# A change to a kernel

A Trainium2 kernel in raw Bass. Each change is traced through the code before it is run; then its result is given, and at the end why.

## The inputs

From the reference program:

~~~python
D_MODEL = 1024
BATCH = 1
SEQ = 256
DEPTH = 2
HEAD_DIM = 64
MIX_WIDTH = D_MODEL
N_HEADS_A = (MIX_WIDTH // 2) // (2 * HEAD_DIM)
DV_A = 2 * HEAD_DIM
N_HEADS_B = (MIX_WIDTH // 2) // HEAD_DIM
DILATED_PATTERNS = ((128, 1), (512, 4), (2048, 16))
N_HEADS_C = (MIX_WIDTH // 2) // HEAD_DIM
MOBA_BLOCK = 256
MOBA_TOPK = 3
MOBA_Q_CHUNK = 16
N_HEADS_D = (MIX_WIDTH // 2) // HEAD_DIM
FORGET_BIAS_INIT = 4.0
Q_BLOCK = 128
NUM_BUCKETS = 32
MAX_DISTANCE = 128
N_BIAS_HEADS = max(N_HEADS_A + N_HEADS_B, N_HEADS_C)
D_FF = -(-8 * D_MODEL // (3 * 256)) * 256
LN_EPS = 1e-5
DEEPNORM_ALPHA = (2 * DEPTH) ** 0.25
DEEPNORM_BETA = (8 * DEPTH) ** -0.25
ATTN_SCALE = HEAD_DIM ** -0.5
AB_SIZES = [N_HEADS_A * 2 * HEAD_DIM, N_HEADS_A * 2 * HEAD_DIM, N_HEADS_A * DV_A,
            N_HEADS_B * HEAD_DIM, N_HEADS_B * HEAD_DIM, N_HEADS_B * HEAD_DIM]
CD_SIZES = [N_HEADS_C * HEAD_DIM] * 3 + [N_HEADS_D * HEAD_DIM] * 3 + [N_HEADS_D]
IN_AB = sum(AB_SIZES)
def setup_inputs(seed=0):
    out = dict(first_inputs(seed))
    for name, value in second_inputs(seed + 1).items():
        if name != "x":
            out[name + "_2"] = value
    return out
def setup_inputs(seed=0):
    import zlib
    import numpy as np
    out = dict(_drawn_inputs(seed))
    spreads = {}
    factors = {'b_ada': 2.987,
     'diff_subln_g': 8.0,
     'forget_b': 24.696,
     'ssd_conv_b_2': 3.359,
     's5_a_re_2': 64.0,
     's5_b_re_2': 2.892,
     's5_b_im_2': 2.887,
     's5_c_re_2': 2.883,
     's5_c_im_2': 2.886,
     's5_b_glu_2': 8.0,
     'attn_q_norm_2': 8.0,
     'attn_k_norm_2': 8.0,
     'attn_rel_bias_2': 8.0,
     'pool_scale_2': 3.12}
    for name, (base, spread) in spreads.items():
        noise = np.random.default_rng([zlib.crc32(name.encode()), seed]).standard_normal(out[name].shape)
        drawn = base * np.exp(spread * noise) if base else spread * noise
        out[name] = jnp.asarray(drawn.astype(out[name].dtype))
    for name, factor in factors.items():
        out[name] = (out[name] * factor).astype(out[name].dtype)
    return out
~~~

## The kernel

This version passes the check below. Parts that the changes do not touch are left out, as marked.

~~~python
from contextlib import ExitStack
import numpy as np
import concourse.bass as bass
from concourse import mybir
F32 = mybir.dt.float32
F32R = mybir.dt.float32r
BF16 = mybir.dt.bfloat16
ACT = mybir.ActivationFunctionType
ALU = mybir.AluOpType
AX = mybir.AxisListType
P = 128
T = 256
TT = T // P
D = 1024
KC = D // P
FF = 2816
UC = 256
FC = FF // UC
# ... lines 19 to 24 stand in the diff
LAMBDA_INIT = 0.2
LN_EPS, RMS_EPS = 1e-5, 1e-6
NEG = -1.0e30
TOEP = 384
_PHASES = [("ab", 12), ("o_ab", 4), ("ff0", 33), ("cd", 12), ("o_cd", 4), ("ff1", 33), ("f1a", 33), ("even", 8),
# ... lines 30 to 35 left out
PROJ = {"ab": 0, "cd": 12, "even": 24, "odd": 32}
# ... lines 37 to 41 left out
C_FF1, C_MIX, C_FF2, C_CONVB, C_CONVW, C_SSDN, C_GLUB, C_PSCALE, C_S5D, C_SUBLN, C_QN, C_KN = (
    0, 16, 32, 48, 56, 88, 92, 96, 100, 104, 105, 106)
NCOL = 107
# ... lines 45 to 59 left out
    add = np.stack([causal] * 4 + [dilated] * 8 + [causal] * 8).astype(np.float32)
# ... lines 61 to 66 left out
def build_program(nc, a, out):
    ctx = ExitStack()
    with ctx:
        def sb(name, shape, dt=F32):
            return ctx.enter_context(nc.sbuf_tensor("s_" + name, shape, dt))
        def sem(name):
            return ctx.enter_context(nc.semaphore(name))
        bank = [ctx.enter_context(nc.psum_tensor(f"bank{i}", [P, 512], F32)) for i in range(8)]
# ... lines 75 to 78 left out
        t32 = sb("t32", [P, KC, T])
        hH = sb("hH", [P, KC, T], F32R)
        hL = sb("hL", [P, KC, T], F32R)
        mix = sb("mix", [P, 10368])
        aH = sb("aH", [P, 2, T], F32R)
        aL = sb("aL", [P, 2, T], F32R)
        late = sb("late", [P, 10240])
        ident = sb("ident", [P, P])
        ones = sb("ones", [P, P])
        zeros = sb("zeros", [P, 640], BF16)
        cols = sb("cols", [P, NCOL])
        colC = sb("colC", [P, 48])
        adaC = sb("adaC", [P, 2, 32])
        flip = sb("flip", [P, P])
        lower = sb("lower", [P, P])
        upper = sb("upper", [P, P])
# ... lines 95 to 101 stand in the diff
        lnS = sb("lnS", [P, 4, 16])
        rowR = sb("rowR", [P, T])
        nat = t32[:].rearrange("p k t -> p (k t)").rearrange("p (a n) -> p a n", a=TT)
        def carve(region, at, *shape):
            size = int(np.prod(shape))
            v = region[:, at:at + size]
            if len(shape) == 2:
                return v.rearrange("p (a b) -> p a b", a=shape[0])
            if len(shape) == 3:
                return v.rearrange("p (a b c) -> p a b c", a=shape[0], b=shape[1])
            return v
# ... lines 113 to 115 left out
        bias = carve(mix, 6144, 12, T)
# ... lines 117 to 128 left out
        gate1 = sb("gate1", [P, 2, D])
# ... lines 130 to 133 left out
        proj_evac = sem("proj_evac")
# ... lines 135 to 140 left out
        ssq_ready, diag_ready, row_mm, row_ready, g_scaled, u_scaled = (
            sem(n) for n in ("ssq_ready", "diag_ready", "row_mm", "row_ready", "g_scaled", "u_scaled"))
# ... lines 143 to 147 left out
        v_step, a_step, g_step, p_step = sem("v_step"), sem("a_step"), sem("g_step"), sem("p_step")
        setup_in, toep_out, toep_in, out_done = (sem(s) for s in ("setup_in", "toep_out", "toep_in", "out_done"))
        events = {}
        def ev(name):
            if name not in events:
                events[name] = sem("e_" + name)
            return events[name]
# ... lines 155 to 190 left out
        RMS = {n: i for i, n in enumerate(["f1a", "even", "f2a", "f1b", "odd", "f2b"])}
# ... lines 192 to 213 left out
        ROW_AT = {n: 0 if n in RFFN else T for n in RMS}
# ... lines 215 to 228 left out
        uT = carve(mix, 5144, 4, T)
        xsn = carve(mix, 6168, TT, 512)
        xdt = carve(mix, 7192, TT, 512)
        G = carve(mix, 8216, 2, 384)
        W = carve(mix, 8984, 2, 384)
# ... lines 234 to 252 stand in the diff
        wpool = carve(late, 3072, 4, P)
        sig = carve(mix, 0, 4, T)
        def head_bcast(h):
            return ident[0:8, h:h + 1].to_broadcast([8, P])
# ... lines 257 to 261 left out
        T32_ODD = {"ab": 0, "ff0": 2, "cd": 4, "ff1": 6, "f1a": 8, "even": 10}
        LN_TR = {0: "ff0", 1: "cd", 2: "ff1", 3: "f1a"}
        XPART = {n: i for i, n in enumerate(["even", "f2a", "f1b", "odd", "f2b"])}
        F8 = [late[0:8, 5632 + T * i:5632 + T * i + T] for i in range(4)]
        F8H, F8L = aH[0:8, 0, :], aL[0:8, 0, :]
        head_one = aH[0:8, 1, 0:8]
        sq8 = carve(late, 5632, TT, 512)
        rows_c = mix[0:8, SET + 2080:SET + 2208]
# ... lines 270 to 275 stand in the diff
                for i, src in enumerate((cumT, dtT)):
                    at = 16 * tt + 8 * i
                    last = pe.transpose(bank[2][:, at:at + 8], src[:, tt * P:tt * P + P], ident[0:8, 0:8])
            last.then_inc(ev("dtc_tr"), 1)
            pe.wait_ge(ev("xbc_silu"), 4)
            for tt in range(TT):
                for c in range(4):
                    last = pe.transpose(bank[tt][:, c * P:c * P + P], xbcT[:, c, tt * P:tt * P + P], ident[:])
            last.then_inc(ev("xs_tr"), 1)
            for g in range(2):
                B, C = xbcT[:, 4 + g, :], xbcT[:, 6 + g, :]
                mm(bank[3 + g][:, 0:T], B[:, 0:P], C, start=True, stop=True)
                mm(bank[3 + g][:, T:T + P], B[:, P:T], C[:, P:T], start=True, stop=True).then_inc(ev("g_mm"), 1)
            pe.wait_ge(ev("xsn_ready"), 1)
            for s in range(9):
                if s < 8:
                    if s >= 2:
                        pe.wait_ge(ev("arg_done"), s - 1)
                    mm(bank[5 + s % 2][:, 0:T], head_bcast(s), cumT, start=True, stop=True).then_inc(ev("bc_ready"), 1)
                if s >= 1:
                    h = s - 1
                    pe.wait_ge(ev("w_done"), h + 1)
                    w, c = W[:, h % 2, :], slice(HD * h, HD * h + HD)
# ... lines 299 to 340 stand in the diff
            A(xsn[:, 1, :], bank[1][:], ACT.Copy).then_inc(ev("xsn_ready"), 1)
            act_e.wait_ge(ev("g_mm"), 2)
            A(G[:, 0, :], bank[3][:, 0:384], ACT.Copy)
            A(G[:, 1, :], bank[4][:, 0:384], ACT.Copy).then_inc(ev("g_ready"), 1)
# ... lines 345 to 359 stand in the diff
        def even_dve(dve, step, split_py, transposed, lower_part):
            TTn, TS, STT = dve.tensor_tensor, dve.tensor_scalar, dve.scalar_tensor_tensor
            u0, n0 = PROJ["even"], START["even"]
            step(dve.memset(xpad[:, :, 0:3], 0.0))
            def dt_logs():
                dve.wait_ge(ev("dt_mm"), 1)
                step(TTn(sp8[1], bank[7][0:8, 0:T], rowR[0:8, :], ALU.mult))
                step(TS(sp8[1], sp8[1], a8[:, 1:2], None, ALU.add))
                STT(sp8[0], sp8[1], -1.0, sp8[1], ALU.mult, ALU.min).then_inc(ev("dt_abs"), 1)
            def dt_cum():
                dve.wait_ge(ev("dt_ln"), 1)
                step(STT(dtT, sp8[1], 0.0, sp8[0], ALU.max, ALU.add))
                step(TS(sp8[2], dtT, small[0:8, 175:176], -1.0, ALU.mult, ALU.mult))
                dve.tensor_tensor_scan(cumT, ones[0:8, 0:1].to_broadcast([8, T]), sp8[2], 0.0, ALU.mult, ALU.add)\
                    .then_inc(ev("dt_cum"), 1)
            def evacuate(u):
# ... lines 376 to 378 left out
                dst = xpad[:, 2 * u - 4:2 * u - 2, 3:259] if u < 6 else uT[:, 2 * u - 12:2 * u - 10, :]
                TTn(dst, src, rowR[:].unsqueeze(1).to_broadcast([P, 2, T]), ALU.mult).then_inc(proj_evac, 1)
            def conv(u):
                dve.wait_ge(proj_evac, u0 + u + 1 + EVAC0)
# ... lines 383 to 393 left out
            for u in range(8):
# ... lines 395 to 399 left out
                if u == 2:
                    dt_logs()
                if 3 <= u <= 6:
# ... lines 403 to 408 stand in the diff
                step(TTn(xdt[:, tt, :].rearrange("p (h d) -> p h d", d=HD), xsn[:, tt, :].rearrange("p (h d) -> p h d", d=HD),
                         ccol[:, tt, 8:16].unsqueeze(2).to_broadcast([P, 8, HD]), ALU.mult))
            dve.wait_ge(ev("g_ready"), 1)
            for s in range(9):
                if s < 8:
# ... lines 414 to 417 left out
                    c0, c1 = ccol[:, 0, s:s + 1], ccol[:, 1, s:s + 1]
                    STT(w[:, 0:P], upper[:], c0, bc[:, 0:P], ALU.subtract, ALU.add)
                    TS(w[:, P:2 * P], bc[:, P:T], c0, None, ALU.subtract)
                    STT(w[:, 2 * P:3 * P], upper[:], c1, bc[:, P:T], ALU.subtract, ALU.add).then_inc(ev("arg_done"), 1)
# ... lines 422 to 427 left out
            for tt in range(TT):
# ... lines 429 to 433 left out
                step(TTn(xdt[:, tt, :], y, y, ALU.mult))
            dve.reduce_sum(hstat[:, 0, 0:4], xdt.rearrange("p a (g d) -> p (a g) d", g=2), AX.X).then_inc(ev("ssd_var"), 1)
            dve.wait_ge(ev("ssd_std"), 1)
            step(dve.reciprocal(hstd[:, 1, 0:4], hstd[:, 0, 0:4]))
            for tt in range(TT):
                y = nat[:, tt, 0:512].rearrange("p (g d) -> p g d", g=2)
# ... lines 440 to 472 stand in the diff
                if o % 2:
                    last.then_inc(t32_ready, 1)
            for g in (2, 3):
                lower_part(TR["o_even"], g)
        def odd_pe(pe, mm, transposed, attention):
            pe.wait_ge(proj_evac, PROJ["odd"] + 8 + EVAC0)
            for i, src in enumerate((qn, kn)):
                pe.wait_ge(ev("qk_norm"), i + 1)
                for c in range(4):
                    b = bank[2 * i + c // 2]
                    for tt in range(TT):
                        at = (c % 2) * T + tt * P
# ... lines 485 to 495 left out
        def odd_act(act_e, A, transposed, upper_part, attention):
            act_e.wait_ge(ev("qk_tr"), 1)
            for b in range(2):
                last = A(qT[:, 2 * b:2 * b + 2, :], bank[b][:].rearrange("p (c t) -> p c t", c=2), ACT.Copy,
                         scale=cols[:, C_QN:C_QN + 1])
# ... lines 501 to 504 left out
            for g in range(4):
                last = A(t32[:, 4 + g, :], bank[6 + g // 2][:, (g % 2) * T:(g % 2) * T + T], ACT.Copy,
                         scale=cols[:, C_PSCALE + g:C_PSCALE + g + 1])
# ... lines 508 to 511 left out
        def odd_dve(dve, step, split_py, transposed, lower_part, attention):
            TTn, TS = dve.tensor_tensor, dve.tensor_scalar
            def head_square(i, z):
                dve.wait_ge(proj_evac, PROJ["odd"] + 2 * i + 2 + EVAC0)
# ... lines 516 to 552 left out
        def pooling(pool, step):
            pool.wait_ge(proj_evac, PROJ["odd"] + 8 + EVAC0)
            src, at = uTo, 0
# ... lines 556 to 629 left out
        def _(pool):
# ... lines 631 to 660 left out
            pool.dma_start(bias[:, 0:12, :], toep_tile(0, 12)).then_inc(toep_in, 16)
# ... lines 662 to 667 left out
            def load_ln(l, n):
                pool.dma_start(lnv[:, 0, :], a["ln_g"][l, n:n + 1, :].to_broadcast([P, D])).then_inc(ln_loaded, 16)
                pool.dma_start(lnv[:, 1, :], a["ln_b"][l, n:n + 1, :].to_broadcast([P, D])).then_inc(ln_loaded, 16)
            for l in range(2):
                pool.wait_ge(nat_ready, 2 * TR[("o_ab", "o_cd")[l]] + 2)
                load_ln(l, 0)
                if l == 0:
                    pool.dma_start(bias[:, 0:8, :], toep_tile(12, 8)).then_inc(toep_in, 16)
# ... lines 676 to 681 left out
                    with pool.Fori(0, 2) as m:
                        with pool.Fori(0, 2) as j:
                            ada(1, 0, m * 3072 + j * 512 + 2048, (m * 2 + j) * 8 + 48)
            pool.wait_ge(ln_used, 4)
# ... lines 686 to 735 stand in the diff
            pool.wait_ge(flip_out, FLIP0["odd"] + 4)
            pool.memset(bias[0:64, 0:8, 192:256], NEG).then_inc(ev("band_mask"), 1)
            pooling(pool, step)
        @block.scalar
        def _(act_e):
            step = Chain(act_e, a_step)
            A = act_e.activation
            def split(slot, n, turn):
# ... lines 744 to 747 left out
                A(wH[:, slot, :], raw[:, slot, :], ACT.Copy).then_inc(hi_ready, 1)
            def split_py(n):
                split(n % RING, n, n // RING + 1)
            def ada_evac(slot, cnt, gdst=None, cdst=None, b=None):
                act_e.wait_ge(ada_mm[slot], cnt + 2)
                if gdst is not None:
                    A(gdst, bank[7][:], ACT.Copy, bias=1.0).then_inc(ada_out[slot], 1)
                else:
                    A(cdst, bank[b or (0, 3)[slot]][:, 0:4], ACT.Copy).then_inc(ada_out[slot], 1)
            def upper_part(name, g):
# ... lines 758 to 761 left out
                A(hH[:, 2 * g:2 * g + 2, :], t32[:, 2 * g:2 * g + 2, :], ACT.Copy).then_inc(th_ready, 1)
            def transposed(name, scale=None, offset=0.0, groups=4, direct=False):
                for g in range(groups):
                    if not direct:
                        if g % 2 == 0:
                            act_e.wait_ge(tr_done, TRD[name] + g + 2)
                            for c in (2 * g + 2, 2 * g + 3):
                                last = A(t32[:, c, :], bank[5 + g][:, (c % 2) * T:(c % 2) * T + T], ACT.Identity,
                                         scale=scale(c), bias=offset(c) if offset else 0.0)
# ... lines 771 to 774 left out
                    for c in (2 * g, 2 * g + 1):
                        last = A(hH[:, c, :], bank[4 + g][:, (c % 2) * T:(c % 2) * T + T], ACT.Copy,
                                 scale=scale(c) if scale else 1.0)
# ... lines 778 to 805 left out
            def attention(name):
                g0, heads = HEAD0[name], HEADS[name]
                def probs(g):
                    act_e.wait_ge(s_max, g + 1)
                    for tt, (lo, hi) in enumerate(((0, 128), (128, 384))):
                        last = A(sP[:, g % 3, lo:hi], sP[:, g % 3, lo:hi], ACT.Exp, scale=-1.0,
                                 bias=mx[:, g % 3, tt:tt + 1], accum_out=sums[:, g % 4, tt:tt + 1])
# ... lines 813 to 926 left out
            A(s5c[:, 9, :], s5c[:, 8, :], ACT.Sin, scale=0.5).then_inc(ev("s5_sin"), 1)
            A(s5c[:, 1, :], s5c[:, 8, :], ACT.Sin).then_inc(ev("s5_sin"), 1)
# ... lines 929 to 935 left out
            for l, (p, o, f) in enumerate((("ab", "o_ab", "ff0"), ("cd", "o_cd", "ff1"))):
                joined = lambda at, e: (lambda c: lnS[:, e, at + c:at + c + 1])
                if l == 1:
# ... lines 939 to 942 left out
                    A(F8[0], F8[0], ACT.Ln, bias=1.0).then_inc(ev("fd_ln"), 1)
                    act_e.wait_ge(ev("fd_cum"), 1)
                    A(head_one, ident[0:8, 0:8], ACT.Copy)
                    A(F8H, F8[3], ACT.Copy).then_inc(ev("forget_hi"), 1)
                qkv(p, l)
                attention(p)
                if l == 0:
                    act_e.wait_ge(ev("sub_var"), 1)
                    A(hstd[:, 0, 0:8], hstat[:, 0, 0:8], ACT.Sqrt, bias=eps_ln, scale=1.0 / P).then_inc(ev("sub_std"), 1)
# ... lines 952 to 963 left out
            for l, (f1, p, o, f2) in enumerate((("f1a", "even", "o_even", "f2a"), ("f1b", "odd", "o_odd", "f2b"))):
# ... lines 965 to 971 left out
                    square(f1, 1)
                else:
                    rms_turned(f1, gain(C_FF1), True)
# ... lines 975 to 984 stand in the diff
                    act_e.wait_ge(unit_used, n + USED0 + 1)
                    if u < (2, 6)[l]:
                        if u == 0:
                            act_e.wait_ge(diag_ready, 2 * RMS[p] + 2)
                        dst = (zn if l == 0 else (qn, kn, v)[u // 2])[:, :, 256 * (u % 2):256 * (u % 2) + 256]
                        for tt in range(TT):
                            last = A(dst[:, tt, :], bank[4 + u % 3][:, tt * UC:tt * UC + UC], ACT.Copy, scale=rstd[:, tt:tt + 1])
                        last.then_inc(proj_evac, 1)
                    if u == 0:
                        row_copy(p)
                    if l == 1 and u in (3, 5):
                        i = (u - 3) // 2
                        act_e.wait_ge(ev("qk_var"), i + 1)
                        A(hstd[:, i, :], hstat[:, i, :], ACT.Sqrt, bias=eps_rms, scale=1.0 / HD).then_inc(ev("qk_std"), 1)
                    if l == 0 and u == 3:
                        act_e.wait_ge(ev("dt_abs"), 1)
                        step(A(sp8[0], sp8[0], ACT.Exp))
# ... lines 1002 to 1008 stand in the diff
                for u in range(2):
                    split_py(START[o] + u + RING)
                rms_turned(f2, gain(C_FF2), True, early=START[o] + 2 + RING)
                ffn(f2)
        @block.vector
        def _(dve):
            step = Chain(dve, v_step)
            TTn, TS, STT = dve.tensor_tensor, dve.tensor_scalar, dve.scalar_tensor_tensor
            def split(slot, n):
# ... lines 1018 to 1020 left out
                TTn(wL[:, slot, :], raw[:, slot, :], wH[:, slot, :].bitcast(F32), ALU.subtract).then_inc(lo_ready, 1)
# ... lines 1022 to 1036 left out
            def lower_part(r, g):
                dve.wait_ge(th_ready, 4 * r + g + 1)
                TTn(hL[:, 2 * g:2 * g + 2, :], t32[:, 2 * g:2 * g + 2, :], hH[:, 2 * g:2 * g + 2, :].bitcast(F32),
                    ALU.subtract).then_inc(tl_ready, 1)
            def transposed(name, scale=None, offset=None, whole=True, groups=4, direct=False):
# ... lines 1042 to 1055 left out
                for g in range(groups):
# ... lines 1057 to 1060 left out
                    for c in (2 * g, 2 * g + 1):
                        src, dst = bank[4 + g][:, (c % 2) * T:(c % 2) * T + T], t32[:, c, :]
# ... lines 1063 to 1084 left out
            def attention(name):
                g0, heads = HEAD0[name], HEADS[name]
                nfox = [0]
                def maxima(i):
# ... lines 1089 to 1104 left out
                    for tt, (lo, hi, bb) in enumerate(((0, 128, b0), (128, 384, b1))):
                        last = dve.tensor_tensor_reduce(out=sP[:, g % 3, lo:hi], in0=bank[g % 3][:, lo:hi], in1=bb,
                                                        scale=-1.0, scalar=3.0e38, op0=ALU.add, op1=ALU.min,
                                                        accum_out=mx[:, g % 3, tt:tt + 1])
                    last.then_inc(s_max, 1)
                def normalise(i):
# ... lines 1111 to 1117 left out
                    for tt in range(TT):
                        src, dst = bank[5 + g % 2][:, tt * dv:tt * dv + dv], nat[:, tt, oc:oc + dv]
# ... lines 1120 to 1410 left out
        def _(pe):
# ... lines 1412 to 1474 left out
            def transposed(name, src, chunks=KC):
                for tt in range(TT):
# ... lines 1477 to 1480 left out
                    for k in range(chunks):
                        at = (k % 2) * T + tt * P
                        dst, piece = bank[4 + k // 2][:, at:at + P], src[:, tt, k * P:k * P + P]
# ... lines 1484 to 1488 left out
            def row_bc(name):
                pe.wait_ge(diag_ready, 2 * RMS[name] + 2)
                for tt in range(TT):
                    at = ROW_AT[name] + tt * P
# ... lines 1493 to 1603 left out
            pe.transpose(bank[0][:, 0:8], rows_c, ident[0:8, 0:8]).then_inc(ev("c_cols"), 1)
# ... lines 1605 to 1609 left out
            mm(bank[1][0:20, 0:TOEP], table, onehot, start=True, stop=True).then_inc(ev("toep_mm"), 1)
# ... lines 1611 to 1613 left out
            pe.transpose(bank[2][:, 128:176], rowC, ident[0:48, 0:48]).then_inc(ev("cols_tr"), 1)
            pe.wait_ge(ev("lam_row"), 1)
            mm(bank[2][:, 256:257], ones[0:1, :], lam[0:1, 5:6], start=True, stop=True).then_inc(ev("lam_col"), 1)
# ... lines 1617 to 1622 left out
            for l, (p, o, f) in enumerate((("ab", "o_ab", "ff0"), ("cd", "o_cd", "ff1"))):
# ... lines 1624 to 1630 left out
                pe.wait_ge(proj_evac, PROJ[p] + 12 + EVAC0)
# ... lines 1632 to 1645 left out
                ffn(f, with_ada=(l == 0))
            for l, (f1, p, o, f2) in enumerate((("f1a", "even", "o_even", "f2a"), ("f1b", "odd", "o_odd", "f2b"))):
                if l == 1:
                    flipped("odd", 48)
# ... lines 1650 to 1660 stand in the diff
                for u in range(8):
                    n, k = START[p] + u, PROJ[p] + u
                    pe.wait_ge(proj_evac, k + EVAC0 - 2)
                    (toks_unit if u < (2, 6)[l] else cols_unit)(n % RING, n, bank[4 + u % 3], p if u == 0 else None)
                    if u == 0:
                        if l == 0:
                            pe.wait_ge(t32_ready, T32["even"] + 2)
                            pe.wait_ge(t32_odd, T32_ODD["even"] + 2)
# ... lines 1669 to 1689 left out
~~~

## The check

Each version is built for the chip and then run in the instruction-level simulator with its race detector on. The run must end, and the outputs must be finite and agree with the reference within bounds. A version can fail by a data race, a semaphore race, a deadlock, NaN or inf, wrong values, a read of memory that it has not written, or a refusal by the build. The simulator fills memory that was never written with NaN and refuses most reads of bytes that still belong to an earlier tile.

## Change 1, to the kernel above

~~~diff
--- before.py
+++ after.py
@@ -19,6 +19,8 @@
 UNIT = 2048
 RING = 3
 HD = 64
+CHUNK = 4
+CHUNKS = T // CHUNK
 NUM_BUCKETS, MAX_DISTANCE = 32, 128
 ATTN_SCALE = HD ** -0.5
 ALPHA = 4 ** 0.25
@@ -95,7 +97,7 @@
         silc = sb("silc", [P, KC])
         wsmall = sb("wsmall", [P, 2, KC, 8])
         small = sb("small", [P, 512])
-        s5c = sb("s5c", [P, 12, 16])
+        s5c = sb("s5c", [P, 16, 16])
         poolc = sb("poolc", [P, 64])
         diag = sb("diag", [P, TT, P])
         lnC = sb("lnC", [P, 64])
@@ -234,19 +236,31 @@
         cumT = mix[0:8, 9752:10008]
         dtT = mix[0:8, 10008:10264]
         sp8 = [xsn[0:8, i, 0:T] for i in range(2)] + [xdt[0:8, i, 0:T] for i in range(2)]
-        BP = carve(mix, 8216, 2, 16, 32)
         Cpad = carve(mix, 9240, 2, 4, P)
-        RB = carve(late, 8192, 2, 4, P)
-        CT = carve(late, 9216, 2, 4, P)
-        cosT = carve(late, 0, 16, T)
-        sinT = carve(late, 4096, 16, T)
-        s5w = [carve(mix, 2560 * i, 5, 512) for i in range(2)]
-        yT = carve(mix, 6168, 4, T)
+        SD = carve(late, 0, 2, 16, P)
+        SO = carve(late, 4096, 2, 16, P)
+        cosT = carve(late, 8192, 16, CHUNKS)
+        sinT = carve(late, 9216, 16, CHUNKS)
+        turn5 = carve(late, 8192, 2, 1024)
+        CT0 = carve(mix, 6168, 2, 16, 32)
+        sot = [carve(mix, 7192 + 512 * i, 16, 32) for i in range(2)]
+        ML = gate1[:].rearrange("p a (n c) -> p (a n) c", c=P)
+        lag = t32[:, 2:4, :].rearrange("p a (b c) -> p (a b) c", c=P)
+        uR = carve(mix, 1024, 16, CHUNKS)
+        magT = carve(mix, 2048, 16, CHUNKS)
+        s5a = [carve(mix, at, 2, 512) for at in (0, 3072)]
+        s5d = [carve(mix, at, 2, 512) for at in (4096, 5120)]
+        s5p = [carve(mix, at, 2, 512) for at in (7192, 6168)]
+        yT = t32[:, 4:8, :]
         gl = carve(mix, 7192, 4, T)
         wglu = carve(mix, 8216, 4, 512)
         bbin = carve(mix, 2048, 2, 16, 16)
-        bbt = carve(mix, 2560, 2, 16, 16)
-        tabt = carve(mix, 3072, 2, 16, P)
+        bb = carve(mix, 2560, 2, 16, 16)
+        bbt = carve(mix, 3072, 2, 16, 16)
+        tabt = carve(mix, 3584, 2, 16, 32)
+        idq = small[:, 456:488]
+        def power(k):
+            return s5c[:, 3 + 2 * k, :], s5c[:, 4 + 2 * k, :]
         qn, kn = carve(mix, 1024, TT, 512), carve(mix, 3072, TT, 512)
         uTo = carve(mix, 8192, 4, T)
         pool_s = [carve(late, 1024 * i, 4, T) for i in range(3)]
@@ -270,6 +284,18 @@
         rowL = mix[0:64, SET + 2208:SET + 2336]
         def even_pe(pe, mm, transposed, attention):
             u0 = PROJ["even"]
+            pe.wait_ge(ev("so_ready"), 1)
+            pe.wait_ge(ev("sd_ready"), 1)
+            pe.wait_ge(ev("dt_abs"), 1)
+            pe.wait_ge(row_ready, RMS["even"] + 1)
+            for n in range(16):
+                m, q = n // 4, 32 * (n % 4)
+                for part, (lo, size) in enumerate(((0, 32), (32, 96))):
+                    for ri in range(2):
+                        rhs = CT0[:, ri, n, :] if part == 0 else SO[:, ri, n, 0:96]
+                        last = mm(bank[7][q:q + 32, m * P + lo:m * P + lo + size], SD[:, ri, n, 96:128], rhs,
+                                  start=(ri == 0), stop=(ri == 1))
+            last.then_inc(ev("lag_mm"), 1)
             pe.wait_ge(proj_evac, u0 + 8 + EVAC0)
             pe.wait_ge(ev("dt_cum"), 1)
             for tt in range(TT):
@@ -299,42 +325,60 @@
                     mm(bank[0][:, c], w[:, 0:P], xdt[:, 0, c], start=True, stop=True)
                     mm(bank[1][:, c], w[:, P:2 * P], xdt[:, 0, c], start=True, stop=False)
                     mm(bank[1][:, c], w[:, 2 * P:3 * P], xdt[:, 1, c], start=False, stop=True).then_inc(ev("y_mm"), 1)
+                if s < 8:
+                    if s == 0:
+                        pe.wait_ge(ev("lag_ready"), 1)
+                        pe.wait_ge(ev("lag_zero"), 1)
+                    else:
+                        pe.wait_ge(ev("sd_out"), s)
+                    for i in range(4):
+                        f = 4 * s + i
+                        last = pe.transpose(bank[7][:, i * P:i * P + P], SD[:, f // 16, f % 16, :], ident[:])
+                    last.then_inc(ev("sd_tr"), 1)
+            pe.wait_ge(ev("sd_out"), 8)
+            pe.wait_ge(ev("u_turned"), 1)
+            for h in range(2):
+                for n in range(8):
+                    for ri in range(2):
+                        last = mm(bank[(2, 6)[h] + ri][:, CHUNKS * n:CHUNKS * n + CHUNKS], SD[:, ri, 8 * h + n, :],
+                                  uR[:, 8 * h + n, :], start=True, stop=True)
+                last.then_inc(ev("s5_drive"), 1)
             transposed("o_even", nat, 4)
-            def drive(i):
-                if i >= 2:
-                    pe.wait_ge(ev("s5_state"), i - 1)
-                m, j = i // 4, 32 * (i % 4)
-                for ri in range(2):
-                    last = mm(bank[6 + i % 2][:, T * ri:T * ri + T], RB[j:j + 32, ri, m, :], uT[j:j + 32, m, :],
-                              start=True, stop=True)
-                last.then_inc(ev("s5_drive"), 1)
-            drive(0)
-            for i in range(16):
-                if i < 15:
-                    drive(i + 1)
-                m, j = i // 4, 32 * (i % 4)
-                pe.wait_ge(ev("s5_cos"), i + 1)
-                pe.wait_ge(ev("s5_sine"), i + 1)
-                if m >= 2 and j == 0:
-                    pe.wait_ge(ev("s5_y"), m - 1)
-                pc, ps = s5w[i % 2][:, 3, :], s5w[i % 2][:, 4, :]
-                for n, (ri, z) in enumerate(((0, pc[:, 0:T]), (0, ps[:, T:2 * T]), (1, ps[:, 0:T]), (1, pc[:, T:2 * T]))):
-                    last = mm(bank[2 + m % 2][j:j + 32, 0:T], CT[:, ri, m, j:j + 32], z, start=(n == 0), stop=(n == 3))
-                last.then_inc(ev("s5_used"), 1)
+            pe.wait_ge(ev("ssd_done"), 1)
+            pe.wait_ge(ev("local_ready"), 1)
+            for h in range(2):
+                pe.wait_ge(ev("s5_mine"), h + 1)
+                pe.wait_ge(ev("s5_lower"), h + 1)
+                for i in range(8):
+                    n, at = 8 * h + i, CHUNKS * i
+                    back = slice(CHUNKS * i, CHUNKS * i + CHUNKS - 1)
+                    mm(bank[h][:, at:at + CHUNKS], ML[:, n, :], uR[:, n, :], start=True, stop=False)
+                    for k, (ri, z) in enumerate(((0, s5p[h][:, 0, back]), (0, s5d[h][:, 1, back]),
+                                                 (1, s5p[h][:, 1, back]), (1, s5d[h][:, 0, back]))):
+                        last = mm(bank[h][:, at + 1:at + CHUNKS], SO[:, ri, n, :], z, start=False, stop=(k == 3))
+                last.then_inc(ev("s5_out"), 1)
             pe.wait_ge(ev("gelu_done"), 4)
             pe.wait_ge(ev("glu_in"), 16)
             for o in range(4):
                 if o >= 2:
                     pe.wait_ge(ev("sig_done"), o - 1)
                 for k in range(4):
-                    last = mm(bank[o % 2][:, 0:T], wglu[:, k, o * P:o * P + P], gl[:, k, :], start=(k == 0), stop=(k == 3))
+                    last = mm(bank[2 + o % 2][:, 0:T], wglu[:, k, o * P:o * P + P], gl[:, k, :], start=(k == 0), stop=(k == 3))
                 last.then_inc(ev("glu_mm"), 1)
-        def even_act(act_e, A, transposed, upper_part):
+        def y_back(op, h, j, copy):
+            for q in range(4):
+                dst = yT[32 * q:32 * q + 32, 2 * h:2 * h + 2, :].rearrange("p m (c j) -> p m c j", j=CHUNK)[:, :, :, j]
+                src = bank[h][32 * j:32 * j + 32, :].rearrange("p (m q c) -> p m q c", m=2, q=4)[:, :, q, :]
+                last = op(dst, src, ACT.Copy) if copy else op(dst, src)
+            return last
+        def even_act(act_e, A, step, transposed, upper_part):
             for k in range(4):
                 act_e.wait_ge(ev("conv_done"), k + 1)
                 xs = xbcT[:, 2 * k:2 * k + 2, :]
                 A(xs, xs, ACT.Silu).then_inc(ev("xbc_silu"), 1)
             A(zn, zn, ACT.Silu).then_inc(ev("z_silu"), 1)
+            act_e.wait_ge(ev("lag_mm"), 1)
+            A(lag[:, :, 32:P], bank[7][:].rearrange("p (m c) -> p m c", c=P)[:, :, 32:P], ACT.Copy).then_inc(ev("lag_ready"), 1)
             act_e.wait_ge(ev("dtc_ready"), 1)
             act_e.wait_ge(ev("xs_tr"), 1)
             A(xsn[:, 0, :], bank[0][:], ACT.Copy)
@@ -345,15 +389,30 @@
             for h in range(8):
                 act_e.wait_ge(ev("arg_done"), h + 1)
                 A(W[:, h % 2, :], W[:, h % 2, :], ACT.Exp).then_inc(ev("dec_done"), 1)
+                act_e.wait_ge(ev("sd_tr"), h + 1)
+                A(SD[:, h // 4, 4 * (h % 4):4 * (h % 4) + 4, :], bank[7][:].rearrange("p (n c) -> p n c", c=P), ACT.Copy)\
+                    .then_inc(ev("sd_out"), 1)
+                if h == 0:
+                    act_e.wait_ge(proj_evac, PROJ["even"] + 8 + EVAC0)
+                q = 32 * (h // 2)
+                for j in (2 * (h % 2), 2 * (h % 2) + 1):
+                    last = A(uR[32 * j:32 * j + 32].rearrange("p (m q) c -> p m q c", q=4)[:, :, h // 2, :],
+                             uT[q:q + 32].rearrange("p m (c j) -> p m c j", j=CHUNK)[:, :, :, j], ACT.Copy)
+            last.then_inc(ev("u_turned"), 1)
+            A(magT, s5c[:, 13, :].unsqueeze(2).to_broadcast([P, 16, CHUNKS]), ACT.Copy).then_inc(ev("mag_in"), 1)
             act_e.wait_ge(ev("ssd_var"), 1)
             A(hstd[:, 0, 0:4], hstat[:, 0, 0:4], ACT.Sqrt, bias=eps_rms, scale=1.0 / 256).then_inc(ev("ssd_std"), 1)
             transposed("o_even", lambda c: cols[:, C_SSDN + c:C_SSDN + c + 1], groups=2, direct=True)
-            for m in range(4):
-                act_e.wait_ge(ev("s5_y"), m + 1)
-                A(gl[:, m, :], yT[:, m, :], ACT.Gelu_apprx_tanh).then_inc(ev("gelu_done"), 1)
+            for h in range(2):
+                act_e.wait_ge(ev("s5_out"), h + 1)
+                step(y_back(A, h, 2, copy=True))
+                step(y_back(A, h, 3, copy=True))
+                act_e.wait_ge(ev("s5_y"), h + 1)
+                for m in (2 * h, 2 * h + 1):
+                    A(gl[:, m, :], yT[:, m, :], ACT.Gelu_apprx_tanh).then_inc(ev("gelu_done"), 1)
             for o in range(4):
                 act_e.wait_ge(ev("glu_mm"), o + 1)
-                A(sig[:, o, :], bank[o % 2][:, 0:T], ACT.Sigmoid, bias=cols[:, C_GLUB + o:C_GLUB + o + 1])\
+                A(sig[:, o, :], bank[2 + o % 2][:, 0:T], ACT.Sigmoid, bias=cols[:, C_GLUB + o:C_GLUB + o + 1])\
                     .then_inc(ev("sig_done"), 1)
             upper_part("o_even", 2)
             upper_part("o_even", 3)
@@ -403,6 +462,10 @@
                     conv(u - 1)
             dve.wait_ge(ev("dtc_tr"), 1)
             dve.tensor_copy(ccol, bank[2][:, 0:32].rearrange("p (a n) -> p a n", a=TT)).then_inc(ev("dtc_ready"), 1)
+            dve.wait_ge(ev("lag_mm"), 1)
+            for m in range(4):
+                last = STT(lag[:, m, 0:32], idq, cols[:, C_S5D + m:C_S5D + m + 1], bank[7][:, m * P:m * P + 32], ALU.mult, ALU.add)
+            last.then_inc(ev("lag_zero"), 1)
             dve.wait_ge(ev("dtc_ready"), 1)
             dve.wait_ge(ev("xsn_ready"), 1)
             for tt in range(TT):
@@ -440,33 +503,29 @@
                 TTn(y, y, hstd[:, 1, 2 * tt:2 * tt + 2].unsqueeze(2).to_broadcast([P, 2, 256]), ALU.mult).then_inc(nat_ready, 1)
             dve.wait_ge(nat_ready, 2 * TR["o_even"] + 2)
             dve.sem_inc(ev("ssd_done"), 1)
+            dve.wait_ge(ev("mag_in"), 1)
+            step(dve.memset(magT[:, :, 0:1], 0.0))
+            for h in range(2):
+                re, im = bank[(2, 6)[h]][:], bank[(3, 7)[h]][:]
+                c5, s5 = turn5[:, 0, 512 * h:512 * h + 512], turn5[:, 1, 512 * h:512 * h + 512]
+                z, w = s5a[h], s5d[h]
+                mag = magT.rearrange("p n c -> p (n c)")[:, 512 * h:512 * h + 512]
+                dve.wait_ge(ev("s5_drive"), h + 1)
+                TTn(z[:, 0, :], re, c5, ALU.mult)
+                TTn(w[:, 0, :], im, s5, ALU.mult)
+                TTn(z[:, 1, :], im, c5, ALU.mult)
+                step(TTn(w[:, 1, :], re, s5, ALU.mult))
+                TTn(z[:, 0, :], z[:, 0, :], w[:, 0, :], ALU.add)
+                step(TTn(z[:, 1, :], z[:, 1, :], w[:, 1, :], ALU.subtract))
+                dve.tensor_tensor_scan(z[:, 0, :], mag, z[:, 0, :], 0.0, ALU.mult, ALU.add).then_inc(ev("s5_lo"), 1)
+                step(dve.tensor_tensor_scan(z[:, 1, :], mag, z[:, 1, :], 0.0, ALU.mult, ALU.add))
+                TTn(w[:, 0, :], z[:, 1, :], c5, ALU.mult)
+                STT(w[:, 1, :], z[:, 1, :], -1.0, s5, ALU.mult, ALU.mult).then_inc(ev("s5_mine"), 1)
             transposed("o_even", lambda c: cols[:, C_SSDN + c:C_SSDN + c + 1], groups=2, direct=True)
-            def s5_out(m):
-                dve.wait_ge(ev("s5_used"), 4 * m + 4)
-                STT(yT[:, m, :], uT[:, m, :], cols[:, C_S5D + m:C_S5D + m + 1], bank[2 + m % 2][:, 0:T], ALU.mult, ALU.add)\
-                    .then_inc(ev("s5_y"), 1)
-            for i in range(16):
-                a_, b_, g_, pc, ps = (s5w[i % 2][:, n, :] for n in range(5))
-                two = lambda z: z.rearrange("p (r t) -> p r t", r=2)
-                C2 = cosT[:, i, :].unsqueeze(1).to_broadcast([P, 2, T])
-                S1, d = sinT[:, i, :], bank[6 + i % 2]
-                lo, hi = slice(0, T), slice(T, 2 * T)
-                dve.wait_ge(ev("s5_drive"), i + 1)
-                if i >= 2:
-                    dve.wait_ge(ev("s5_used"), i - 1)
-                TTn(two(a_), two(d[:]), C2, ALU.mult)
-                STT(b_[:, lo], d[:, hi], -1.0, S1, ALU.mult, ALU.mult)
-                step(TTn(b_[:, hi], d[:, lo], S1, ALU.mult))
-                step(TTn(a_, a_, b_, ALU.add))
-                mag = s5c[:, 4, i:i + 1].to_broadcast([P, T])
-                dve.tensor_tensor_scan(g_[:, lo], mag, a_[:, lo], 0.0, ALU.mult, ALU.add)
-                dve.tensor_tensor_scan(g_[:, hi], mag, a_[:, hi], 0.0, ALU.mult, ALU.add).then_inc(ev("s5_state"), 1)
-                dve.wait_ge(ev("s5_state"), i + 1)
-                TTn(pc[:, lo], g_[:, lo], cosT[:, i, :], ALU.mult)
-                STT(pc[:, hi], g_[:, hi], -1.0, cosT[:, i, :], ALU.mult, ALU.mult).then_inc(ev("s5_cos"), 1)
-                if i % 4 == 0 and i:
-                    s5_out(i // 4 - 1)
-            s5_out(3)
+            for h in range(2):
+                dve.wait_ge(ev("s5_out"), h + 1)
+                y_back(dve.tensor_copy, h, 0, copy=False)
+                y_back(dve.tensor_copy, h, 1, copy=False).then_inc(ev("s5_y"), 1)
             for o in range(4):
                 dve.wait_ge(ev("sig_done"), o + 1)
                 last = TTn(t32[:, 4 + o, :], yT[:, o, :], sig[:, o, :], ALU.mult)
@@ -686,50 +745,96 @@
             load(bbin[:, 0], a["s5_b_re_2"][0].rearrange("(n g) p i -> (g p) n i", g=2), ev("s5_in"))
             load(bbin[:, 1], a["s5_b_im_2"][0].rearrange("(n g) p i -> (g p) n i", g=2), ev("s5_in"))
             pool.memset(Cpad[:], 0.0).then_inc(ev("cpad_zero"), 1)
-            step(pool.memset(BP[:], 0.0))
+            step(pool.memset(SD, 0.0))
+            step(pool.memset(ML, 0.0))
             pool.wait_ge(ev("cpad_zero"), 1)
             for ri, c in enumerate(("s5_c_re_2", "s5_c_im_2")):
                 for g in range(8):
                     load(Cpad[16 * g:16 * g + 16, ri, :, 64 * (g % 2):64 * (g % 2) + 64],
                          a[c][0].rearrange("(m g) i p -> g i m p", g=8)[g], ev("s5_in"))
+            def complex_mul(dst, u, w, tmp):
+                step(pool.tensor_tensor(tmp[0], u[0], w[0], ALU.mult))
+                step(pool.tensor_tensor(tmp[1], u[1], w[1], ALU.mult))
+                step(pool.tensor_tensor(dst[0], tmp[0], tmp[1], ALU.subtract))
+                step(pool.tensor_tensor(tmp[0], u[0], w[1], ALU.mult))
+                step(pool.tensor_tensor(tmp[1], u[1], w[0], ALU.mult))
+                step(pool.tensor_tensor(dst[1], tmp[0], tmp[1], ALU.add))
+            for q in range(4):
+                r = slice(32 * q, 32 * q + 32)
+                step(pool.tensor_copy(idq[r, :], ident[r, r]))
+            tmp16 = s5c[:, 14, :], s5c[:, 15, :]
+            co, si, mag = s5c[:, 0, :], s5c[:, 1, :], s5c[:, 4, :]
+            step(pool.tensor_tensor(power(1)[0], mag, co, ALU.mult))
+            step(pool.tensor_tensor(power(1)[1], mag, si, ALU.mult))
+            complex_mul(power(2), power(1), power(1), tmp16)
+            complex_mul(power(3), power(2), power(1), tmp16)
+            complex_mul(power(4), power(2), power(2), tmp16)
+            step(pool.tensor_tensor(tmp16[0], mag, mag, ALU.mult))
+            step(pool.tensor_tensor(s5c[:, 13, :], tmp16[0], tmp16[0], ALU.mult))
+            at = lambda c: (cosT[:, :, c], sinT[:, :, c])
             step(pool.memset(cosT[:, :, 0:1], 1.0))
             step(pool.memset(sinT[:, :, 0:1], 0.0))
-            step(pool.tensor_copy(cosT[:, :, 1:2], s5c[:, 0, :].unsqueeze(2)))
-            step(pool.tensor_copy(sinT[:, :, 1:2], s5c[:, 1, :].unsqueeze(2)))
+            complex_mul(at(2), (co, si), (co, si), tmp16)
+            complex_mul(at(1), at(2), at(2), tmp16)
             k = 1
-            while k < T // 2:
+            while k < CHUNKS // 2:
                 def times(dst, lo, hi, n):
-                    c1, s1 = cosT[:, :, lo:lo + n], sinT[:, :, lo:lo + n]
-                    ck, sk = (t[:, :, hi:hi + 1].to_broadcast([P, 16, n]) for t in (cosT, sinT))
-                    p0, p1 = tabt[:, 0, :, 0:n], tabt[:, 1, :, 0:n]
-                    step(pool.tensor_tensor(p0, c1, ck, ALU.mult))
-                    step(pool.tensor_tensor(p1, s1, sk, ALU.mult))
-                    step(pool.tensor_tensor(cosT[:, :, dst:dst + n], p0, p1, ALU.subtract))
-                    step(pool.tensor_tensor(p0, c1, sk, ALU.mult))
-                    step(pool.tensor_tensor(p1, s1, ck, ALU.mult))
-                    step(pool.tensor_tensor(sinT[:, :, dst:dst + n], p0, p1, ALU.add))
+                    turned = tuple(t[:, :, hi:hi + 1].to_broadcast([P, 16, n]) for t in (cosT, sinT))
+                    complex_mul((cosT[:, :, dst:dst + n], sinT[:, :, dst:dst + n]),
+                                (cosT[:, :, lo:lo + n], sinT[:, :, lo:lo + n]), turned,
+                                (tabt[:, 0, :, 0:n], tabt[:, 1, :, 0:n]))
                 times(2 * k, k, k, 1)
                 times(2 * k + 1, 1, 2 * k, 2 * k - 1)
                 k *= 2
             pool.wait_ge(ev("s5_in"), 16 * 18)
-            fr, fi = (s5c[:, n, :].unsqueeze(2).to_broadcast([P, 16, 16]) for n in (2, 3))
-            br, bi = bbin[:, 0], bbin[:, 1]
-            for ri, (one, two, op) in enumerate(((br, bi, ALU.subtract), (bi, br, ALU.add))):
-                step(pool.tensor_tensor(bbt[:, 0], one, fr, ALU.mult))
-                step(pool.tensor_tensor(bbt[:, 1], two, fi, ALU.mult))
-                for g in range(2):
-                    rows_g = slice(64 * g, 64 * g + 64)
-                    last = pool.tensor_tensor(BP[rows_g, ri, :, 16 * g:16 * g + 16], bbt[rows_g, 0], bbt[rows_g, 1], op)
-                    if g == 0 or ri == 0:
+            f5 = tuple(s5c[:, n, :].unsqueeze(2).to_broadcast([P, 16, 16]) for n in (2, 3))
+            complex_mul((bb[:, 0], bb[:, 1]), (bbin[:, 0], bbin[:, 1]), f5, (bbt[:, 0], bbt[:, 1]))
+            for j in range(CHUNK):
+                k = CHUNK - 1 - j
+                pr, pi = (z.unsqueeze(2).to_broadcast([P, 16, 16]) for z in power(k)) if k else (None, None)
+                for ri, (one, two, op) in enumerate(((bb[:, 0], bb[:, 1], ALU.subtract), (bb[:, 1], bb[:, 0], ALU.add))):
+                    if k:
+                        step(pool.tensor_tensor(bbt[:, 0], one, pr, ALU.mult))
+                        step(pool.tensor_tensor(bbt[:, 1], two, pi, ALU.mult))
+                    for g in range(2):
+                        r, c = slice(64 * g, 64 * g + 64), slice(32 * j + 16 * g, 32 * j + 16 * g + 16)
+                        if k:
+                            last = pool.tensor_tensor(SD[r, ri, :, c], bbt[r, 0], bbt[r, 1], op)
+                        else:
+                            last = pool.tensor_copy(SD[r, ri, :, c], one[r])
+                        if (j, ri, g) != (CHUNK - 1, 1, 1):
+                            step(last)
+            last.then_inc(ev("sd_ready"), 1)
+            pool.wait_ge(ev("sd_ready"), 1)
+            pool.wait_ge(ev("s5_bc"), 1)
+            for k in range(1, CHUNK + 1):
+                pr, pi = (z.unsqueeze(2).to_broadcast([P, 16, 32]) for z in power(k))
+                for ri, (one, two, op) in enumerate(((CT0[:, 0], CT0[:, 1], ALU.add), (CT0[:, 1], CT0[:, 0], ALU.subtract))):
+                    step(pool.tensor_tensor(sot[0], one, pr, ALU.mult))
+                    step(pool.tensor_tensor(sot[1], two, pi, ALU.mult))
+                    last = pool.tensor_tensor(SO[:, ri, :, 32 * k - 32:32 * k], sot[0], sot[1], op)
+                    if (k, ri) != (CHUNK, 1):
                         step(last)
-            last.then_inc(ev("bp_ready"), 1)
+            last.then_inc(ev("so_ready"), 1)
+            pool.wait_ge(ev("so_ready"), 1)
+            pool.wait_ge(ev("lag_ready"), 1)
+            pool.wait_ge(ev("lag_zero"), 1)
+            placed = ML.rearrange("p (m q) c -> p m q c", q=4)
+            for q in range(4):
+                for j in range(CHUNK):
+                    last = pool.tensor_copy(placed[32 * j:32 * j + 32, :, q, 32 * j:P], lag[32 * q:32 * q + 32, :, 0:P - 32 * j])
+                    if (q, j) != (3, CHUNK - 1):
+                        step(last)
+            last.then_inc(ev("local_ready"), 1)
+            pool.wait_ge(ev("local_ready"), 1)
             pool.wait_ge(ev("ssd_done"), 1)
             load(wglu, a["s5_w_glu_2"][0].rearrange("(k p) n -> p k n", p=P), ev("glu_in"))
-            for i in range(16):
-                pool.wait_ge(ev("s5_state"), i + 1)
-                g_, ps = (s5w[i % 2][:, n, :].rearrange("p (r t) -> p r t", r=2) for n in (2, 4))
-                pool.tensor_tensor(ps, g_, sinT[:, i, :].unsqueeze(1).to_broadcast([P, 2, T]), ALU.mult)\
-                    .then_inc(ev("s5_sine"), 1)
+            for h in range(2):
+                pool.wait_ge(ev("s5_lo"), h + 1)
+                if h:
+                    pool.wait_ge(ev("s5_lower"), h)
+                pool.tensor_tensor(s5p[h], s5a[h][:, 0, :].unsqueeze(1).to_broadcast([P, 2, 512]),
+                                   turn5[:, :, 512 * h:512 * h + 512], ALU.mult).then_inc(ev("s5_lower"), 1)
             pool.wait_ge(nat_ready, 2 * TR["f2a"] + 2)
             pool.dma_start(bias[:, 0:8, :], toep_tile(20, 8)).then_inc(toep_in, 16)
             load(wpool, a["pool_w_2"][0].rearrange("g i o -> i g o"), ev("pool_in"))
@@ -975,10 +1080,8 @@
                 ffn(f1)
                 if l == 0:
                     act_e.wait_ge(ev("s5_tr"), 1)
-                    A(RB[:, 0], bank[4][:].rearrange("p (m n) -> p m n", m=4), ACT.Copy)
-                    A(RB[:, 1], bank[5][:].rearrange("p (m n) -> p m n", m=4), ACT.Copy, scale=-1.0)
-                    A(CT[:, 0], bank[6][:].rearrange("p (m n) -> p m n", m=4), ACT.Copy)
-                    A(CT[:, 1], bank[7][:].rearrange("p (m n) -> p m n", m=4), ACT.Copy, scale=-1.0).then_inc(ev("s5_bc"), 1)
+                    A(CT0[:, 0], bank[6][:].rearrange("p (n c) -> p n c", n=16), ACT.Copy)
+                    A(CT0[:, 1], bank[7][:].rearrange("p (n c) -> p n c", n=16), ACT.Copy, scale=-1.0).then_inc(ev("s5_bc"), 1)
                 rms_turned(p, gain(C_MIX), l == 1)
                 for u in range(8):
                     n, k = START[p] + u, PROJ[p] + u
@@ -1002,7 +1105,7 @@
                         A(sp8[0], sp8[0], ACT.Ln, bias=1.0).then_inc(ev("dt_ln"), 1)
                     split_py(n + RING)
                 if l == 0:
-                    even_act(act_e, A, transposed, upper_part)
+                    even_act(act_e, A, step, transposed, upper_part)
                 else:
                     odd_act(act_e, A, transposed, upper_part, attention)
                 sqrt_table()
@@ -1650,11 +1753,10 @@
                 transposed(f1, x)
                 ffn(f1)
                 if l == 0:
-                    pe.wait_ge(ev("bp_ready"), 1)
-                    for i, src in enumerate((BP[:, 0].rearrange("p (m j) c -> p m (j c)", m=4),
-                                             BP[:, 1].rearrange("p (m j) c -> p m (j c)", m=4), Cpad[:, 0], Cpad[:, 1])):
+                    pe.wait_ge(ev("s5_in"), 16 * 18)
+                    for i in range(2):
                         for m in range(4):
-                            last = pe.transpose(bank[4 + i][:, m * P:m * P + P], src[:, m, :], ident[:])
+                            last = pe.transpose(bank[6 + i][:, m * P:m * P + P], Cpad[:, i, m, :], ident[:])
                     last.then_inc(ev("s5_tr"), 1)
                     pe.wait_ge(ev("s5_bc"), 1)
                 transposed(p, x)
~~~

### Trace

1. The hunks, in order.
 - Constants: `CHUNK = 4`, `CHUNKS = 64`.
 - `s5c` grows from 12 to 16 rows of 16 (256 bytes per partition).
 - The views change: `BP`, `RB`, `CT` and `s5w` go; `SD`, `SO`, `turn5`, `CT0`, `sot`, `ML` (on `gate1`), `lag` (on `t32`), `uR`, `magT`, `s5a`, `s5d`, `s5p`, `bb` and `idq` come; `cosT`, `sinT`, `yT`, `bbt` and `tabt` are moved.
 - `even_pe`: adds `lag_mm` on bank 7, transposes of `SD`, drives on banks 2/3 and 6/7, outputs on banks 0/1, and moves the GLU to banks 2/3.
 - `even_act`: adds `lag`, `SD`, `uR` and `magT` copies and `y_back`.
 - `even_dve`: adds `lag_zero`, scans over 512 columns, and `y_back`.
 - Pool: builds powers, tables, `SD`, `SO` and `ML`; `bp_ready` goes, `sd_ready`, `so_ready` and `local_ready` come.
 - Scalar main loop: `CT0` from banks 6/7 before `s5_bc`. PE main loop: waits `s5_in` 288 instead of `bp_ready`.

2. Arithmetic of the tables. `power(1)` is rows 5 and 6, `power(4)` rows 11 and 12, row 13 is mag^4, and rows 14 and 15 are scratch, so 16 rows suffice. `at(2)` takes the doubled angle and `at(1)` the quadrupled one. With k=1, `times(2,1,1,1)` rewrites index 2 and `times(3,1,2,1)` fills 3. With k=16, `times(33,1,32,31)` ends at 63, with n=31 inside the 32 columns of `tabt`. This closes.

3. Arithmetic of the chunks. `SD` columns 32j+16g hold B times power 3-j, and `uR` row 32j+ch holds token 4c+j, so the drive is the chunk's end state. `magT[:, :, 0:1]` is zeroed, so the 512-wide scan restarts at each n. The outputs use `slice(64i, 64i+63)` into columns at+1 onward, which is the previous chunk's state. `SO[1]` is `CT0[1]*pr - CT0[0]*pi`, the negated imaginary part that the old `CT` signs also give. The formulas close.

4. PSUM. In `lag_mm` each start/stop pair is consecutive in one column range, so no open group is cleared. Bank 7 held the dt product, and `pe.wait_ge(ev("dt_abs"), 1)` follows its read. Drives on bank 7 follow `sd_out` 8, and outputs on banks 0/1 follow `ssd_done`. In the output groups the first matmul has start over 64 columns and the next four add to 63 of them before the next n begins. This closes.

5. Who else owns the bytes of `CT0`? `CT0 = carve(mix, 6168, 2, 16, 32)` covers mix 6168 to 7192. `xsn = carve(mix, 6168, TT, 512)` covers the same bytes. The unchanged line `sp8 = [xsn[0:8, i, 0:T] ...] + [xdt[0:8, i, 0:T] ...]` puts `sp8[0]` at 6168..6424 and `sp8[1]` at 6680..6936 on partitions 0 to 7. In `CT0` terms that is n=0..7 of both parts. `sp8[2]` is at 7192..7448, inside `sot[0]` (7192..7704).

6. When does each side run? Scalar writes `CT0` and increments `s5_bc`; PE waits `s5_bc`, then turns x for "even" and projects. At u=2, DVE runs `dt_logs`: after `dt_mm` it writes `sp8[1]` twice, then `sp8[0]`, and increments `dt_abs`. Scalar then applies Exp and Ln to `sp8[0]` at u=3.
 Meanwhile Pool, after `sd_ready` and `s5_bc`, reads `CT0[:, 0]` and `CT0[:, 1]` in eight (k, ri) rounds of three stepped operations to build `SO`, ending in `so_ready`.

7. Is there an edge between those Pool reads and the DVE write? `so_ready` is waited on by PE at the head of `even_pe` and by Pool itself. `even_pe` follows the eight projection units on PE's queue, since its text begins after that loop and then waits for `u0 + 8` evacuations. `dt_logs` runs at u=2 and waits only `dt_mm` in its printed lines; the omitted lines are unchanged and cannot wait on an event that this change introduces. Could `dt_mm` come after `so_ready`? `lag_mm` itself waits `dt_abs`, which needs `dt_mm`, and no unchanged line can carry `so_ready` to DVE before `dt_logs`. PE's waits for `so_ready` and `sd_ready` sit in `even_pe`, so `dt_mm` would have to be issued after them, yet PE waits there for `dt_abs` before issuing anything further. So `dt_mm` precedes them and the DVE write is unordered with Pool's reads. The engines are independent streams joined only by semaphores, as the Trainium skill's architecture overview states. This is a data race on partitions 0 to 7.

8. Does the same overlap also spoil values? `lag_mm` reads `CT0[:, ri, n, :]` as its moving operand after waiting `dt_abs`. By then DVE has written `sp8[0]` and `sp8[1]` over n=0..7 in rows 0 to 7. That order is fixed, so the lag-0 block contracts dt values in place of C on eight of the 128 states. PE does not wait `dt_ln` there, so scalar's Exp and Ln also lack a printed edge to this read. The values are wrong whatever the schedule, apart from the race.

9. `sot` against `sp8[2]`. `dt_cum` writes `sp8[2]` after `dt_ln`, while Pool's products sit in `sot[0]` until `so_ready`. No `so_ready` reaches DVE before this, so it is a second race of the same kind.

10. The removed `bp_ready`. It put all Pool table work before PE's s5 transposes and hence before the projection. Now PE waits only for the 18 loads. `bbin`, `bb`, `bbt` and `tabt` occupy mix 2048..4608 until `sd_ready`. The definitions of `zn`, `xpad` and `xbcT` are left out; their sizes, 1024, 2072 and 2048, sum to 5144, exactly where `uT` begins. If they lie there, DVE's evacuation into `xpad` can also overtake Pool's reads. The verdict does not need this.

11. Remaining places. `ML` is filled after `lag_ready` and `lag_zero`, and PE waits `local_ready`. Pool's `s5p[0]` at 7192 overlays `xdt` after `ssd_done`; `wglu` at 8216 overlays `G` and `W` after the same event. `s5p[1]` at 6168 overlays `xsn`, dead by then. `gl` at 7192 overlays `s5p[0]`, but scalar waits `s5_out` 1 first, after PE's reads. These close.

12. Weighing. The Pool reads of `CT0` against DVE's writes through `sp8` have no order on any schedule, and they come earlier in the program than the corrupted `lag_mm`, whose effect only appears in the outputs. No deadlock shows: the new waits of Pool, PE, scalar and DVE each lead back to earlier work. The forecast is a data race, with wrong values as the second reading.

Verdict before the run: it fails with a data race (chance of passing: 4 in 100).

### Result

The version failed with a data race.

~~~text
RaceCondition: Single-core race (core 0)
WRITE(s_mix) without proper synchronization with prior op READ(s_mix) which is Pool instruction #225, but this WRITE is only synchronized with Pool instructions through #77.
Prior Instruction I-951 :  PL TensorCopy wait:S[g_step]>=132 out=[dt.float32@s_late_set+96:[[10240, 64], [128, 16], [1, 16]]] in=[dt.float32@s_mix_set+2560:[[10368, 64], [1, 256]]]  update:S[g_step]++1
Current Instruction I-3867 : DVE Memset out=[dt.float32@s_mix_set+1024:[[10368, 128], [259, 8], [1, 3]]] mode=Const constant=0  update:S[v_step]++1
~~~

## Trying a fix

Step 10 found it: Pool #225 (I-951) reads `bb` at mix 2560 while DVE I-3867 clears `xpad` from 1024, `bp_ready` being gone. DVE must await `so_ready`; steps 6, 8 and 9 require another `CT0` place. `lag` likely needs DVE to await `local_ready` before `t32` is rewritten.

~~~diff
--- before.py
+++ after.py
@@ -243,5 +243,5 @@
         sinT = carve(late, 9216, 16, CHUNKS)
         turn5 = carve(late, 8192, 2, 1024)
-        CT0 = carve(mix, 6168, 2, 16, 32)
+        CT0 = carve(mix, 8216, 2, 16, 32)
         sot = [carve(mix, 7192 + 512 * i, 16, 32) for i in range(2)]
         ML = gate1[:].rearrange("p a (n c) -> p (a n) c", c=P)
@@ -420,4 +420,5 @@
             TTn, TS, STT = dve.tensor_tensor, dve.tensor_scalar, dve.scalar_tensor_tensor
             u0, n0 = PROJ["even"], START["even"]
+            dve.wait_ge(ev("so_ready"), 1)
             step(dve.memset(xpad[:, :, 0:3], 0.0))
             def dt_logs():
@@ -505,4 +506,5 @@
             dve.sem_inc(ev("ssd_done"), 1)
             dve.wait_ge(ev("mag_in"), 1)
+            dve.wait_ge(ev("local_ready"), 1)
             step(dve.memset(magT[:, :, 0:1], 0.0))
             for h in range(2):
~~~

`so_ready` follows every Pool read of `bb` and `sot`, and none of its producers needs `even_dve`, so no cycle forms. `CT0` at 8216..9240 ends where `Cpad` starts; `G` and `W` are written only after PE instructions behind `lag_mm`. `local_ready` needs only earlier DVE work. The risk is a hidden fault in left-out users of `late`, `gate1` or `small`, or in the new arithmetic, neither of which the stopped run reached in full. Chance of passing: 72 in 100.

The patched version failed with a data race.

~~~text
PsumBankConflict: PSUM bank conflict (core 0): DVE READ(bank7) and the earlier Activation READ(bank7) both use PSUM bank 7, partitions 0-31, and nothing orders them: the earlier instruction is Activation instruction #496 and engine DVE is only synchronized with Activation instructions through #490. Two engines may not access one 2048-byte PSUM bank within the same 32-partition quadrant at the same time, reads included and whether or not their bytes overlap (here partitions 0-127 on Activation and 0-127 on DVE): the bank is one single-ported RAM per partition and the hardware does not arbitrate. On trn2 the NEFF runs to completion and NRT reports TRAINIUM_NC_ERROR_TYPE_PSUM_COLLISION (NRT_EXEC_COMPLETED_WITH_ERR, code 1004), a colliding read can return corrupted data and a colliding Activation or DVE write is mostly dropped; measured for every pairing of a PE write, an Activation read or write and a DVE read or write in one block, clean across quadrants and across banks. Order the two with a semaphore wait, or put them on different banks. (neuron-cc's scheduler fences such pairs, in a
~~~

### A second try, on top of the first

The first race is gone: the run now stops at a PSUM conflict that it had hidden, and the first cause stands. The message pairs a DVE read of bank 7 with Activation instruction #496, while DVE knows Activation only through #490; its tail is cut. In the change, `lag_mm` releases both readers: scalar copies columns 32 to 127 of each block for `lag_ready`, and DVE's four `STT` operations read columns 0 to 31 for `lag_zero`. Both cover all 128 partitions. Disjoint columns do not help, since the bank is one RAM per partition, as the Trainium skill's PSUM page says. A repair can order the two reads. DVE can wait `lag_ready`, which itself follows `lag_mm`. The `y_back` readers split bank rows 0-63 and 64-127, so they need nothing.

~~~diff
--- before.py
+++ after.py
@@ -464,5 +464,5 @@
             dve.wait_ge(ev("dtc_tr"), 1)
             dve.tensor_copy(ccol, bank[2][:, 0:32].rearrange("p (a n) -> p a n", a=TT)).then_inc(ev("dtc_ready"), 1)
-            dve.wait_ge(ev("lag_mm"), 1)
+            dve.wait_ge(ev("lag_ready"), 1)
             for m in range(4):
                 last = STT(lag[:, m, 0:32], idq, cols[:, C_S5D + m:C_S5D + m + 1], bank[7][:, m * P:m * P + 32], ALU.mult, ALU.add)
~~~

DVE then reads bank 7 only after scalar's copy has completed. Scalar reaches `lag_ready` from `conv_done` 4, its own Silu work and `lag_mm`, all of which DVE has already fed, and the copy precedes scalar's wait for `dtc_ready`; no cycle forms. PE's next write to bank 7 still waits for both events. Later stages, the halves `h` and the outputs, have not been shown to run, so a further hidden fault remains possible. Chance of passing: 77 in 100.

The patched version passed the check.

The pass confirms that both reported faults are gone; the patched version was not run on a chip. `so_ready` at the head of `even_dve` orders more than the memset needs, as `sd_ready` follows the last read of `bb`. With `sd_ready` there, a wait for `so_ready` before `dt_cum` writes `sp8[2]` would protect `sot`. "steps 6, 8 and 9 require another `CT0` place" is false: only step 8 needs a move, one that puts `CT0` and `sp8` on different bytes. The `local_ready` wait guesses at left-out lines; no run tested it alone.

## Why change 1 failed

In the version before the change, `pe.wait_ge(ev("bp_ready"), 1)` put Pool's table work before PE's s5 transposes, and DVE likely inherited that order through waits in left-out lines. The new wait for `s5_in` does not cover the table work that Pool does after issuing the loads. The rule of the first message is that a write needs an order after an earlier read of its bytes. A chip would be harmed too: the Trainium skill's architecture overview calls unsynchronised access to the same memory a real hazard, and zeros could enter B.

The second rule is that two engines may not access one bank in one 32-partition quadrant without an order, reads included. Before the change no `lag_mm` gave bank 7 two such readers.

The trace in hindsight. The deciding pair was not the one ranked first. Steps 5 to 7 settled on `sp8` over `CT0`; the run stopped earlier, at the `xpad` memset over `bb`. Step 10 had the cause, the lost `bp_ready`, with a guess at the left-out place of `xpad` that the message confirms at 1024. It named the evacuation instead of the memset.

Step 4, "This closes", is false, as the second run shows: scalar's `lag` copy and DVE's `STT` both read bank 7 after the same `lag_mm`, with nothing between them.

The `sp8` overlap recounts correctly (6168 and 6680 lie inside 6168 to 7192) and is a further fault that no run reported. The patched version moves `CT0` off those bytes.

To carry over. When a change removes a wait such as `bp_ready`, list every scratch view that the waited-for work still reads or writes. For each, find the first later access by any engine that conflicts with it, including a small memset at the head of the next phase.
